# A change to a kernel

A Trainium2 kernel in raw Bass. Each change is traced through the code before it is run; then its result is given, and at the end why.

## The reference

~~~python
import jax, jax.numpy as jnp
from jax import lax
import numpy as np
D_MODEL = 1024
BATCH = 1
SEQ = 512
DEPTH = 1
GLA_HEADS = 4
GLA_QK = D_MODEL // 2
GLA_V = D_MODEL
GLA_DK = GLA_QK // GLA_HEADS
GLA_DV = GLA_V // GLA_HEADS
GLA_LOWRANK = 16
GLA_LOGIT_NORM = 16.0
HGRN_EXPAND = 128
HGRN_HEADS = D_MODEL // HGRN_EXPAND
HGRN_K = D_MODEL
HGRN_V = D_MODEL
HGRN_DV = HGRN_V // HGRN_HEADS
D_FF = ((8 * D_MODEL // 3 + 255) // 256) * 256
CONV_W = 3
CHUNK = 64
EPS = 1e-6
IN_SIZES = (GLA_QK, GLA_QK, GLA_V, GLA_V, GLA_LOWRANK,
            HGRN_K, HGRN_K, HGRN_V, HGRN_V, D_MODEL, D_MODEL)
D_IN = sum(IN_SIZES)
kernel_name = "hybrid_gla_hgrn2_convffn_adaln"
def rmsnorm(x, w):
    x32 = x.astype(jnp.float32)
    return x32 * lax.rsqrt(jnp.mean(x32 * x32, axis=-1, keepdims=True) + EPS) * w.astype(jnp.float32)
def chunk_gated_linear_attn(q, k, v, log_g, scale):
    B, T, H, dk = q.shape
    dv = v.shape[-1]
    N = T // CHUNK
    def blk(t):
        return t.astype(jnp.float32).reshape(B, N, CHUNK, H, t.shape[-1]).transpose(0, 3, 1, 2, 4)
    q, k, v, log_g = blk(q) * scale, blk(k), blk(v), blk(log_g)
    b = jnp.cumsum(log_g, axis=3)
    b_ref = b[..., CHUNK // 2 - 1:CHUNK // 2, :]
    b_last = b[..., -1:, :]
    causal = jnp.tril(jnp.ones((CHUNK, CHUNK), dtype=bool))
    scores = jnp.einsum('bhnik,bhnjk->bhnij', q * jnp.exp(b - b_ref), k * jnp.exp(b_ref - b))
    scores = jnp.where(causal, scores, 0.0)
    o_intra = jnp.einsum('bhnij,bhnjv->bhniv', scores, v)
    chunk_state = jnp.einsum('bhnjk,bhnjv->bhnkv', k * jnp.exp(b_last - b), v)
    chunk_decay = jnp.exp(b_last[..., 0, :])
    def step(S, inp):
        d, u = inp
        return d[..., None] * S + u, S
    _, S_prev = lax.scan(step, jnp.zeros((B, H, dk, dv), jnp.float32),
                         (jnp.moveaxis(chunk_decay, 2, 0), jnp.moveaxis(chunk_state, 2, 0)))
    S_prev = jnp.moveaxis(S_prev, 0, 2)
    o_inter = jnp.einsum('bhnik,bhnkv->bhniv', q * jnp.exp(b), S_prev)
    return (o_intra + o_inter).transpose(0, 2, 3, 1, 4).reshape(B, T, H, dv)
def token_mixer(h, w_in, w_gk2, b_gk2, gla_norm_w, lb, hgrn_norm_w, w_out):
    B, T, _ = h.shape
    proj = h @ w_in
    idx = np.cumsum(np.array(IN_SIZES))[:-1].tolist()
    gq, gk, gv, gg, glr, hq, hf, hi, hg, ma, mb = jnp.split(proj, idx, axis=-1)
    def heads(t, n):
        return t.reshape(B, T, n, t.shape[-1] // n)
    log_alpha = jax.nn.log_sigmoid((glr @ w_gk2 + b_gk2).astype(jnp.float32)) / GLA_LOGIT_NORM
    o_a = chunk_gated_linear_attn(heads(gq, GLA_HEADS), heads(gk, GLA_HEADS), heads(gv, GLA_HEADS),
                                  heads(log_alpha, GLA_HEADS), GLA_DK ** -0.5)
    y_a = (rmsnorm(o_a, gla_norm_w) * jax.nn.silu(heads(gg, GLA_HEADS))).reshape(B, T, GLA_V)
    sf = jax.nn.sigmoid(hf.astype(jnp.float32))
    f = lb + (1.0 - lb) * sf
    key = (1.0 - lb) * jax.nn.sigmoid(-hf.astype(jnp.float32))
    o_b = chunk_gated_linear_attn(heads(jax.nn.silu(hq), HGRN_HEADS), heads(key, HGRN_HEADS),
                                  heads(hi, HGRN_HEADS), heads(jnp.log(f), HGRN_HEADS), HGRN_EXPAND ** -0.5)
    y_b = (rmsnorm(o_b, hgrn_norm_w) * jax.nn.silu(heads(hg, HGRN_HEADS))).reshape(B, T, HGRN_V)
    merged = jax.nn.sigmoid(ma) * y_a + jax.nn.sigmoid(mb) * y_b
    return merged @ w_out
def conv_ffn(h, w_up, conv_w, conv_b, w_down):
    u = h @ w_up
    u = lax.conv_general_dilated(u, conv_w[:, None, :].astype(u.dtype), window_strides=(1,),
                                 padding=[(CONV_W - 1, 0)],
                                 dimension_numbers=('NWC', 'WIO', 'NWC'),
                                 feature_group_count=2 * D_FF) + conv_b
    gate, up = jnp.split(u, 2, axis=-1)
    return (jax.nn.silu(gate) * up) @ w_down
def setup_inputs(seed: int = 0) -> dict:
    key = jax.random.key(seed)
    ks = jax.random.split(key, 20)
    def nrm(k, shape, scale):
        return jax.random.normal(k, shape, jnp.float32) * scale
    return {
        "x": nrm(ks[0], (BATCH, SEQ, D_MODEL), 1.0),
        "c": nrm(ks[1], (BATCH, D_MODEL), 1.0),
        "w_ada": nrm(ks[2], (DEPTH, D_MODEL, 6 * D_MODEL), 0.5 * D_MODEL ** -0.5),
        "b_ada": nrm(ks[3], (DEPTH, 6 * D_MODEL), 0.02),
        "norm_mix_w": 1.0 + nrm(ks[4], (DEPTH, D_MODEL), 0.02),
        "w_in": nrm(ks[5], (DEPTH, D_MODEL, D_IN), D_MODEL ** -0.5),
        "w_gk2": nrm(ks[6], (DEPTH, GLA_LOWRANK, GLA_QK), GLA_LOWRANK ** -0.5),
        "b_gk2": nrm(ks[7], (DEPTH, GLA_QK), 0.1),
        "gla_norm_w": 1.0 + nrm(ks[8], (DEPTH, GLA_DV), 0.02),
        "hgrn_lb": nrm(ks[9], (DEPTH + 1, HGRN_K), 0.1),
        "hgrn_norm_w": 1.0 + nrm(ks[10], (DEPTH, HGRN_DV), 0.02),
        "w_out": nrm(ks[11], (DEPTH, D_MODEL, D_MODEL), D_MODEL ** -0.5),
        "norm_ffn_w": 1.0 + nrm(ks[12], (DEPTH, D_MODEL), 0.02),
        "w_up": nrm(ks[13], (DEPTH, D_MODEL, 2 * D_FF), D_MODEL ** -0.5),
        "conv_w": nrm(ks[14], (DEPTH, CONV_W, 2 * D_FF), CONV_W ** -0.5),
        "conv_b": nrm(ks[15], (DEPTH, 2 * D_FF), 0.02),
        "w_down": nrm(ks[16], (DEPTH, D_FF, D_MODEL), D_FF ** -0.5),
        "final_norm_w": 1.0 + nrm(ks[17], (D_MODEL,), 0.02),
    }
def reference(x, c, w_ada, b_ada, norm_mix_w, w_in, w_gk2, b_gk2, gla_norm_w, hgrn_lb,
              hgrn_norm_w, w_out, norm_ffn_w, w_up, conv_w, conv_b, w_down, final_norm_w):
    out_dtype = x.dtype
    lb_all = jnp.cumsum(jax.nn.softmax(hgrn_lb.astype(jnp.float32), axis=0), axis=0)
    c_act = jax.nn.silu(c.astype(jnp.float32))
    h_res = x
    for l in range(DEPTH):
        ada = c_act @ w_ada[l] + b_ada[l]
        sh_a, sc_a, g_a, sh_f, sc_f, g_f = [t[:, None, :] for t in jnp.split(ada, 6, axis=-1)]
        h = rmsnorm(h_res, norm_mix_w[l]) * (1.0 + sc_a) + sh_a
        h_res = h_res + g_a * token_mixer(h, w_in[l], w_gk2[l], b_gk2[l], gla_norm_w[l],
                                          lb_all[l], hgrn_norm_w[l], w_out[l])
        h = rmsnorm(h_res, norm_ffn_w[l]) * (1.0 + sc_f) + sh_f
        h_res = h_res + g_f * conv_ffn(h, w_up[l], conv_w[l], conv_b[l], w_down[l])
    return rmsnorm(h_res, final_norm_w).astype(out_dtype)
_drawn_inputs = setup_inputs
def setup_inputs(seed=0):
    import zlib
    import numpy as np
    out = dict(_drawn_inputs(seed))
    spreads = {}
    factors = {'b_ada': 2.736,
     'norm_mix_w': 8.0,
     'w_gk2': 2.728,
     'b_gk2': 8.0,
     'gla_norm_w': 27.145,
     'hgrn_lb': 8.0,
     'hgrn_norm_w': 22.985,
     'norm_ffn_w': 22.748,
     'conv_b': 21.99,
     'final_norm_w': 8.503}
    for name, (base, spread) in spreads.items():
        noise = np.random.default_rng([zlib.crc32(name.encode()), seed]).standard_normal(out[name].shape)
        drawn = base * np.exp(spread * noise) if base else spread * noise
        out[name] = __import__('jax').numpy.asarray(drawn.astype(out[name].dtype))
    for name, factor in factors.items():
        out[name] = (out[name] * factor).astype(out[name].dtype)
    return out
~~~

## The kernel

This version passes the check below. Parts that the changes do not touch are left out, as marked.

~~~python
from contextlib import ExitStack
import concourse.bass as bass
from concourse import mybir
F32 = mybir.dt.float32
F32R = mybir.dt.float32r
BF16 = mybir.dt.bfloat16
U32 = mybir.dt.uint32
ALU = mybir.AluOpType
ACT = mybir.ActivationFunctionType
P = 128
D = 1024
T = 512
KT = D // P
TT = T // P
# ... lines 15 to 24 left out
EPS = 1e-6
# ... lines 26 to 28 left out
HF, HI, HG, MA, MB = (HQ + i * D for i in range(1, 6))
# ... lines 30 to 36 left out
U_OUT = U_MIX + GROUPS * NU
U_UP = U_OUT + KT
U_DOWN = U_UP + 2 * FT
# ... lines 40 to 45 left out
B_PROJ, B_MISC, B_STATE, B_O = 0, 2, 4, 6
V_BANKS = (0, 1, 4, 5)
OUT_BANKS = (0, 1, 4, 5)
TAKE_AFTER = (0, 1, 3, 5)
# ... lines 50 to 89 left out
def build(nc, x, c, w_ada, b_ada, norm_mix_w, w_in, w_gk2, b_gk2, gla_norm_w, hgrn_lb, hgrn_norm_w,
          w_out, norm_ffn_w, w_up, conv_w, conv_b, w_down, final_norm_w, out):
    ctx = ExitStack()
    with ctx:
# ... lines 94 to 109 left out
        cols = sb("cols", [P, 64])
        eps_c, one_c = cols[:, 0:1], cols[:, 1:2]
        c_act = cols[:, 2:10]
        a_mix = cols[:, 10:18]
        lb, omlb = cols[:, 18:26], cols[:, 26:34]
        a_ffn = cols[:, 34:42]
        ssq, rst = cols[:, 45:49], cols[:, 49:53]
        qscale = cols[:, 53:54]
        frs = cols[:, 54:58]
# ... lines 119 to 132 left out
        x_tok = si("x_tok", [P, TT, D])
# ... lines 134 to 143 left out
        ada_w = sm("ada_w", [P, 2, D])
        ada_acc = sm("ada_acc", [P, D])
# ... lines 146 to 171 left out
        hres_tok = sf("hres_tok", [P, TT, D])
        conv = sf("conv", [P, 6, T])
        n_tmp = sf("n_tmp", [P, 2, T])
        rn2 = sf("rn2", [P, T])
        fw_b = sf("fw_b", [P, D])
        p0_hi = sf("p0_hi", [P, T], F32R)
        p0_lo = sf("p0_lo", [P, T], F32R)
        gf_b = sf("gf_b", [P, D])
        gf_dram = nc.dram_tensor("gf_dram", [D], F32, kind="Internal").ap()
        xT_dram = nc.dram_tensor("xT_saved_dram", [P, KT, T], F32, kind="Internal").ap()
        ps = ctx.enter_context(nc.psum_tensor("ps", [P, 8, T], F32))
# ... lines 183 to 266 left out
        ss2_done = sem("ss2_done")
        ha_made = sem("ha_made")
        rn2_step = sem("rn2_step")
        a_ffn_made = sem("a_ffn_made")
        n_made = sem("n_made")
        n_hi_made = sem("n_hi_made")
        n_lo_made = sem("n_lo_made")
# ... lines 274 to 307 left out
        def _(sp):
# ... lines 309 to 311 left out
            for i in range(PIECES):
                if i >= 2:
                    sp.wait_ge(ada0_summed, i - 1)
                for a in range(2):
                    c0 = a * D + 2 * i * P
# ... lines 317 to 326 left out
            def ada_loads(g, ms):
                for m in ms:
# ... lines 329 to 332 left out
                    sp.dma_start(ada_w[:, m % 2], wada_v[:, m, bass.ds(g * D + 2 * D, D)]
# ... lines 334 to 354 left out
            for j in range(KT):
                load(U_OUT + j, wout_v[:, :, j * P:(j + 1) * P], U_OUT + j - RAW + 1)
                if j == 5:
# ... lines 358 to 362 left out
                    sp.dma_start(fw_b[:], final_norm_w.rearrange("(a d) -> a d", a=1).to_broadcast([P, D])
                                 ).then_inc(fw_in, 16)
                if j == 7:
                    sp.wait_ge(gf_saved, 16)
                    sp.dma_start(gf_b[:], gf_dram.rearrange("(a d) -> a d", a=1).to_broadcast([P, D])
                                 ).then_inc(gf_in, 16)
            with sp.Fori(0, 7) as r:
                for m in range(6):
                    u = U_UP + m
                    load(u, wup_v[:, :, bass.ds(r * 3 * P + (m // 2) * P + (m % 2) * D_FF, P)],
                         r * 6 + u - RAW + 1)
            for m in range(2):
                u = U_UP + 42 + m
# ... lines 376 to 392 left out
        def _(pool):
# ... lines 394 to 415 left out
            def times_q(g, h, q):
                s = h % 2
                pool.wait_ge(exp_made, g * 15 + 5 * h + 4)
                pool.tensor_tensor(qs[:, s], qs[:, s], q, ALU.mult).then_inc(qq_made, 1)
                pool.wait_ge(exp_made, g * 15 + 5 * h + 5)
                pool.tensor_tensor(qe[:, s], qe[:, s], q, ALU.mult).then_inc(qq_made, 1)
            def gate_mul(g, j):
                n = S_A + j if j < TT else S_B + j - TT
                pool.wait_ge(taken_act, g * N_ACT + act_count(n))
                pool.tensor_tensor(sg[:, j % 2, 0:2 * P], sg[:, j % 2, 0:2 * P], sg[:, j % 2, 2 * P:T], ALU.mult
# ... lines 426 to 428 left out
                pool.tensor_tensor(gate[:, j], gate[:, j], sg[:, j % 2, 0:2 * P], ALU.mult).then_inc(gated, 1)
            def both(g, t):
                pool.wait_ge(y_made, g * 3 * TT + TT + 2 * t + 2)
                pool.tensor_tensor(gate[:, t], gate[:, t], gate[:, TT + t], ALU.add).then_inc(summed, 1)
# ... lines 433 to 450 left out
            with pool.Fori(0, 7) as r:
                for q in range(3):
                    pool.wait_ge(gate_made, r * 3 + q + 1)
                    pool.wait_ge(conv_made, r * 6 + 2 * q + 2)
                    pool.tensor_tensor(prod[:, bass.ds(r * 3 + q, 1), :].rearrange("p a t -> p (a t)"),
                                       conv[:, 2 * q], conv[:, 2 * q + 1], ALU.mult).then_inc(prod_made, 1)
            pool.wait_ge(gate_made, 22)
            pool.wait_ge(conv_made, 44)
            pool.tensor_tensor(prod[:, 21], conv[:, 0], conv[:, 1], ALU.mult).then_inc(prod_made, 1)
        @block.scalar
        def _(act):
# ... lines 462 to 484 left out
            act.activation(cols[:, 62:63], one_c, ACT.Sigmoid).then_inc(start_act, 1)
            act.wait_ge(c_turned, 1)
            act.activation(c_act, ps[:, 1, 0:KT], ACT.Sigmoid).then_inc(start_act, 1)
            act.activation(cols[:, 61:62], one_c, ACT.Sqrt).then_inc(start_act, 1)
# ... lines 489 to 499 left out
            act.activation(rst[:, :], rst[:, :], ACT.Sqrt).then_inc(start_act, 1)
# ... lines 501 to 515 left out
            for k in range(KT):
                act.wait_ge(xs_made, k + 1)
                act.activation(h_hi[:, k], xs[:, k % 2], ACT.Identity, bias=ada[:, k:k + 1]).then_inc(h_hi_made, 1)
                act.activation(h_full[:, k], xs[:, k % 2], ACT.Identity, bias=ada[:, k:k + 1]
# ... lines 520 to 525 left out
            act.activation(lbt[:, 1:3].rearrange("p a k -> p (a k)"), lbt[:, 1:3].rearrange("p a k -> p (a k)"),
                           ACT.Exp).then_inc(start_act, 1)
            act.wait_ge(lr_done, 1)
            act.activation(lrT[:, :], ps[:, B_MISC], ACT.Copy).then_inc(lr_taken, 1)
            def exps(g, h, inv):
# ... lines 531 to 536 left out
                act.activation(kp[:, s], d_last[:, s], ACT.Exp, scale=-inv).then_inc(exp_made, 1)
                act.activation(decay[:, h], bcum[:, s, CHUNK - 1::CHUNK], ACT.Exp, scale=inv).then_inc(exp_made, 1)
                act.activation(ks[:, s], d_ref[:, s], ACT.Exp, scale=-inv).then_inc(exp_made, 1)
                act.activation(qs[:, s], d_ref[:, s], ACT.Exp, scale=inv).then_inc(exp_made, 1)
                act.activation(qe[:, s], bcum[:, s], ACT.Exp, scale=inv).then_inc(exp_made, 1)
            def softplus(g):
# ... lines 543 to 545 left out
                act.activation(lg[:, 1], lg[:, 1], ACT.Exp, scale=-1.0).then_inc(soft_step, 1)
                act.wait_ge(soft_step, g * 3 + 2)
                act.activation(lg[:, 1], lg[:, 1], ACT.Ln, bias=one_c).then_inc(soft_step, 1)
# ... lines 549 to 561 left out
            def hgrn_rms(g):
# ... lines 563 to 570 left out
                act.activation(cols[:, 62:63], one_c, ACT.Sigmoid)
            def root(g, i, a, b, dv):
                act.wait_ge(sq_made, g * 12 + b)
                act.wait_ge(y_made, g * 12)
                act.activation(rn[:, a:b], rms[:, a:b], ACT.Ln, bias=eps_c, scale=SCALE2 / dv).then_inc(rms_made, 1)
                act.wait_ge(rms_made, g * 2 + i + 1)
                act.activation(rn[:, a:b], rn[:, a:b], ACT.Exp, scale=-0.5).then_inc(rn_made, 1)
# ... lines 578 to 591 left out
            def group(g, first, last):
                v0 = 0 if first else 2
                q0 = 4 if first else 0
                for n in range(NU):
# ... lines 596 to 599 left out
                    if n == 8:
                        for i in range(2):
                            act.wait_ge(sig_made, g * 4 + i + 1)
                            act.activation(lg[:, i], lg[:, i], ACT.Ln, bias=lb[:, bass.ds(g * 2 + i, 1)],
                                           scale=omlb[:, bass.ds(g * 2 + i, 1)]).then_inc(ln_made, 1)
# ... lines 605 to 607 left out
                    if n == 11:
                        exps(g, 2, 1.0)
                    for m in (HI_AT_FIRST if first else HI_AT).get(n, ()):
                        split_hi_g(g, m)
                    if n == 3 and not first:
                        take_merged(g - 1)
                    if n == 12:
                        take_kT(g, 1)
                        take_kT(g, 2)
                    if n == 13:
                        gla_rms(g)
                    if n == 16:
                        hgrn_rms(g)
                    if last and n == 17:
                        merged_hi_early()
                    act.wait_ge(proj_done, g * NU + U_MIX + n + 1)
                    bank = ps[:, V_BANKS[n] if first and n < 4 else B_PROJ + (U_MIX + n) % 2]
                    if v0 <= n < v0 + 4:
                        act.activation(v[:, n - v0], bank, ACT.Copy).then_inc(taken_act, 1)
                    elif n == q0:
                        act.wait_ge(qq_made, g * 6)
                        act.activation(qry[:, 1], bank, ACT.Copy).then_inc(taken_act, 1)
                    elif n == q0 + 1:
                        act.wait_ge(kk_made, g * 6)
                        act.activation(key[:, 1], bank, ACT.Copy).then_inc(taken_act, 1)
                    elif n in (6, 7):
                        i = n - 6
                        if i == 0:
                            act.wait_ge(la_made, g + 1)
                            act.wait_ge(scan_made, g * 3 + 1)
                        else:
                            act.wait_ge(kk_made, g * 6 + 2)
                        act.activation(lg[:, i], bank, ACT.Sigmoid).then_inc(sig_made, 1)
                        act.activation(key[:, i], bank, ACT.Sigmoid, scale=-1.0).then_inc(taken_act, 1)
                    elif S_HQ <= n < S_B:
                        act.wait_ge(qq_made, g * 6 + 2)
                        act.activation(qry[:, n - S_HQ], bank, ACT.Sigmoid).then_inc(sig_made, 1)
                    else:
                        j = n - S_A if n < S_HQ else n - S_B + TT
                        if last and n == NU - 1:
                            merged_hi_late(0, 2)
                        if not first or j >= 2:
                            act.wait_ge(gated, g * 2 * TT + j - 1)
                        act.activation(sg[:, j % 2], bank, ACT.Sigmoid).then_inc(taken_act, 1)
            group(0, True, False)
            with act.Fori(1, GROUPS - 1) as g:
                group(g, False, False)
            group(GROUPS - 1, False, True)
            merged_hi_late(2, 6)
            def split_u(u):
                split_hi(u, 16 * raw_count(u), u - 5)
            split_hi(U_OUT + 2, 16 * raw_count(U_OUT + 2), U_OUT)
            split_hi(U_OUT + 3, 16 * raw_count(U_OUT + 3), U_OUT)
            act.wait_ge(mt_done, GROUPS * TT)
            for k in (6, 7):
# ... lines 663 to 682 stand in the diff
                               ).then_inc(n_hi_made, 1)
            split_u(U_UP + 4)
            split_u(U_UP + 5)
            def conv_unit(r, m):
                u = U_UP + m
                if not (isinstance(r, int) and m < 2):
                    split_hi(u + AHEAD, (r * 2 + raw_count(u + AHEAD)) * 16, r * 6 + u + AHEAD - 5)
                ch = r * 3 + (m // 2) + (m % 2) * FT
                act.wait_ge(proj_done, r * 6 + u + 1)
                act.activation(conv[:, m], ps[:, m], ACT.Identity, bias=vecs[:, bass.ds(ch + V_CONVB, 1)],
                               scale=vecs[:, bass.ds(ch + V_TAP2, 1)]).then_inc(conv_a, 1)
            def silu_unit(r, m):
                act.wait_ge(conv_made, r * 6 + m + 1)
                act.activation(conv[:, m], conv[:, m], ACT.Silu).then_inc(gate_made, 1)
            for m in range(6):
                conv_unit(0, m)
                if m % 2:
                    silu_unit(0, m - 1)
            with act.Fori(1, 7) as r:
                for m in range(6):
                    act.wait_ge(prod_made, r * 3 + m // 2 - 2)
                    conv_unit(r, m)
                    if m % 2:
                        silu_unit(r, m - 1)
            def prod_hi(r, f, free, dst=None):
                act.wait_ge(prod_made, r * 6 + f + 1)
                act.wait_ge(proj_done, free)
                act.activation(dst if dst is not None else h_hi[:, f % 6], prod[:, bass.ds(r * 6 + f, 1), :].rearrange("p a t -> p (a t)"),
                               ACT.Copy).then_inc(p_hi_made, 1)
            act.wait_ge(prod_made, 19)
            for m in range(2):
                u = U_UP + 42 + m
                split_hi(u + AHEAD, 16 * raw_count(u + AHEAD), u + AHEAD - 5)
                if m == 1:
                    prod_hi(0, 0, 0, p0_hi[:])
                act.wait_ge(proj_done, u + 1)
                ch = 21 + m * FT
                act.activation(conv[:, m], ps[:, m], ACT.Identity, bias=vecs[:, V_CONVB + ch:V_CONVB + ch + 1],
                               scale=vecs[:, V_TAP2 + ch:V_TAP2 + ch + 1]).then_inc(conv_a, 1)
            act.wait_ge(conv_made, 43)
            act.activation(conv[:, 0], conv[:, 0], ACT.Silu).then_inc(gate_made, 1)
            for f in range(1, AHEAD):
                prod_hi(0, f, U_DOWN)
            with act.Fori(0, 3) as r:
                for m in range(6):
                    u = U_DOWN + m + AHEAD
                    split_hi(u, (r * 2 + raw_count(u)) * 16, r * 6 + u - 5)
                    prod_hi(r, m + AHEAD, r * 6 + max(u - 5, U_DOWN))
            act.activation(cols[:, 62:63], one_c, ACT.Sqrt).then_inc(start_act, 1)
            for t in range(TT):
                for half in range(2):
                    act.wait_ge(fin_step, 4 * t + 2 * half + 2)
                    act.activation(prod[:, half], hres_tok[:, t, half * T:(half + 1) * T], ACT.Square,
                                   accum_out=fss[:, 2 * t + half:2 * t + half + 1]).then_inc(fsq_made, 1)
                act.wait_ge(frs_made, 2 * t + 2)
                act.activation(frs[:, t:t + 1], frs[:, t:t + 1], ACT.Sqrt, scale=float(D)).then_inc(fsq_made, 1)
                act.wait_ge(fsq_made, 3 * t + 3)
                if t < TT - 1:
                    act.wait_ge(fin_weighed, 2 * t + 2)
                    weighed = prod[:, 4 + 2 * t:6 + 2 * t].rearrange("p a b -> p (a b)")
                    act.activation(weighed, weighed, ACT.Copy, scale=frs[:, t:t + 1]
                                   ).then_inc(fin_made, 1)
                else:
                    act.wait_ge(fin_weighed, 2 * t + 1)
                    act.activation(prod[:, 4 + 2 * t], prod[:, 4 + 2 * t], ACT.Copy, scale=frs[:, t:t + 1]
                                   ).then_inc(fin_last_act, 1)
        @block.vector
        def _(dve):
# ... lines 751 to 757 left out
            dve.memset(cols[:, 0:1], EPS).then_inc(cols_made, 1)
            dve.memset(cols[:, 1:2], 1.0).then_inc(cols_made, 1)
            dve.memset(qscale, float(SCALE2) ** 0.5).then_inc(cols_made, 1)
            dve.wait_ge(start_act, 2)
            dve.tensor_tensor(c_act, ps[:, 1, 0:KT], c_act, ALU.mult).then_inc(start_dve, 1)
            dve.wait_ge(start_dve, 1)
            dve.tensor_copy(c_rep[:], c_act.unsqueeze(2).to_broadcast([P, KT, 32])).then_inc(c_rep_made, 1)
            def ada0_finish(i):
# ... lines 766 to 769 left out
                dve.tensor_tensor(part(ada[:, 0:16]),
                                  ps[:, 3, 0:P].rearrange("p (a b c) -> p a b c", b=2, c=32)[:, :, :, 0],
                                  part(vecs[:, V_BADA:V_BADA + 16]), ALU.add).then_inc(ada0_made, 1)
                dve.wait_ge(ada0_made, 2 * i + 1)
                dve.scalar_tensor_tensor(out=a_mix[:, k0:k0 + 2], in0=ada[:, 8 + k0:10 + k0], scalar=1.0,
                                         in1=vecs[:, V_NMIX + k0:V_NMIX + k0 + 2],
                                         op0=ALU.add, op1=ALU.mult).then_inc(ada0_made, 1)
                dve.wait_ge(ada0_made, 2 * i + 2)
            def x_scaled(k):
# ... lines 779 to 781 left out
                dve.scalar_tensor_tensor(out=xs[:, k % 2], in0=xT[:, k], scalar=a_mix[:, k:k + 1], in1=rb[:],
                                         op0=ALU.mult, op1=ALU.mult).then_inc(xs_made, 1)
            def h_rest(k):
                dve.wait_ge(h_hi_made, k + 1)
                dve.scalar_tensor_tensor(out=h_lo[:, k], in0=xs[:, k % 2], scalar=ada[:, k:k + 1],
                                         in1=h_hi[:, k].bitcast(F32), op0=ALU.add, op1=ALU.subtract
# ... lines 788 to 793 left out
            for t in range(TT):
                if t == TT - 1:
                    dve.wait_ge(start_act, 7)
                    dve.tensor_scalar(rst, ssq, 1.0 / D, EPS, ALU.mult, ALU.add).then_inc(start_dve, 1)
                    dve.wait_ge(start_dve, 2)
                    dve.reciprocal(rst, rst).then_inc(start_dve, 1)
# ... lines 800 to 803 left out
            for t in range(TT):
                dve.tensor_scalar(h_full[:, 7, t * P:(t + 1) * P], ident[:], rst[:, t:t + 1], None,
                                  ALU.mult).then_inc(rdiag_made, 1)
# ... lines 807 to 832 left out
            dve.tensor_tensor(lbt[:, 3], lbt[:, 1], lbt[:, 2], ALU.add).then_inc(start_dve, 1)
            dve.wait_ge(start_dve, 7)
            dve.reciprocal(lbt[:, 4], lbt[:, 3]).then_inc(start_dve, 1)
            dve.wait_ge(start_dve, 8)
            dve.tensor_tensor(lb, lbt[:, 1], lbt[:, 4], ALU.mult).then_inc(start_dve, 1)
            dve.wait_ge(start_dve, 9)
            dve.tensor_scalar(omlb, lb, -1.0, 1.0, ALU.mult, ALU.add).then_inc(start_dve, 1)
            dve.wait_ge(gk2_in, 4 * 16)
            def decays(g, h, b):
# ... lines 842 to 846 left out
                dve.tensor_tensor_scan(bcum[:, b], scan_mask[:], src, 0.0, ALU.mult, ALU.add).then_inc(scan_made, 1)
# ... lines 848 to 852 left out
            def times_k(g, h):
                s = h % 2
                for i, e in enumerate((kp, ks)):
                    dve.wait_ge(exp_made, g * 15 + 5 * h + (1, 3)[i])
                    if h == 0:
                        ins = dve.tensor_tensor(e[:, s], e[:, s], key[:, 1], ALU.mult)
                    else:
                        ins = dve.scalar_tensor_tensor(out=e[:, s], in0=key[:, h - 1],
                                                       scalar=omlb[:, bass.ds(g * 2 + (h - 1), 1)], in1=e[:, s],
                                                       op0=ALU.mult, op1=ALU.mult)
                    ins.then_inc(kk_made, 1)
            def mask_scores(g, h):
# ... lines 865 to 867 left out
                dve.memset(cols[:, 63:64], 0.0)
                dve.copy_predicated(sT[:, h % 2], causal[:].bitcast(U32).unsqueeze(1).to_broadcast([P, TT, P]),
                                    ps[:, MISC_S[h]].rearrange("p (t i) -> p t i", i=P)).then_inc(sT_made, 1)
            def states(g, w):
# ... lines 872 to 874 left out
                for i in range(NCH - 1):
# ... lines 876 to 880 left out
                    else:
                        dve.wait_ge(state_made, g * GROUP_STATES + 7 * w + i)
                        ins = dve.scalar_tensor_tensor(out=state[:, i, side], in0=state[:, i - 1, side],
                                                       scalar=decay[:, w, i:i + 1], in1=u,
                                                       op0=ALU.mult, op1=ALU.add)
                    ins.then_inc(state_made, 1)
            def silu(g, i):
                dve.wait_ge(sig_made, g * 4 + 2 + i + 1)
                dve.tensor_tensor(qry[:, i], ps[:, B_PROJ + (U_MIX + S_HQ + i) % 2], qry[:, i], ALU.mult
                                  ).then_inc(taken_dve, 1)
            def weigh(g, n):
                dve.wait_ge(taken_act, g * N_ACT + act_count(n))
                bank = ps[:, B_PROJ + (U_MIX + n) % 2, 0:2 * P]
                if n < S_HQ:
                    dve.wait_ge(mt_done, g * TT)
                    ins = dve.tensor_tensor(gate[:, n - S_A], bank, gnw_b[:], ALU.mult)
                else:
                    dve.wait_ge(summed, g * TT)
                    ins = dve.tensor_tensor(gate[:, TT + n - S_B].rearrange("p (a b) -> p a b", b=P),
                                            bank.rearrange("p (a b) -> p a b", b=P),
                                            hnw_b[:].unsqueeze(1).to_broadcast([P, 2, P]), ALU.mult)
                ins.then_inc(taken_dve, 1)
            def gla_y(g, t):
                dve.wait_ge(rn_made, g * 2 + 1)
                dve.wait_ge(gated, g * 2 * TT + t + 1)
                dve.scalar_tensor_tensor(out=gate[:, t], in0=ps[:, B_O + t // 2, (t % 2) * 2 * P:(t % 2 + 1) * 2 * P],
                                         scalar=rn[:, t:t + 1], in1=gate[:, t], op0=ALU.mult, op1=ALU.mult
                                         ).then_inc(y_made, 1)
            def hgrn_y(g, t):
                dve.wait_ge(rn_made, g * 2 + 2)
                dve.wait_ge(gated, g * 2 * TT + TT + t + 1)
                for w in range(2):
                    i = TT * (w + 1) + t
                    part = gate[:, TT + t, w * P:(w + 1) * P]
                    dve.scalar_tensor_tensor(out=part, in0=ps[:, O_B[t], w * P:(w + 1) * P], scalar=rn[:, i:i + 1],
                                             in1=part, op0=ALU.mult, op1=ALU.mult).then_inc(y_made, 1)
            def ada_rows(g, m):
                dve.wait_ge(ada_in[m % 2], (g * 4 + m // 2 + 1) * 16)
                if m == 0:
                    dve.wait_ge(ada_summed, g)
                    ins = dve.tensor_scalar(ada_acc[:], ada_w[:, 0], c_act[:, 0:1], None, ALU.mult)
                else:
                    dve.wait_ge(ada_used, g * KT + m)
                    ins = dve.scalar_tensor_tensor(out=ada_acc[:], in0=ada_w[:, m % 2], scalar=c_act[:, m:m + 1],
                                                   in1=ada_acc[:], op0=ALU.mult, op1=ALU.add)
                ins.then_inc(ada_used, 1)
            def gla_z(g):
                dve.wait_ge(z_done, g + 1)
                dve.tensor_scalar(lg[:, 0], ps[:, MISC_Z], vecs[:, bass.ds(g + V_BGK, 1)], None, ALU.add
# ... lines 930 to 940 left out
            def group(g, first, last):
# ... lines 942 to 946 left out
                for n in range(NU):
# ... lines 948 to 962 left out
                    if first and n == 7:
                        dve.wait_ge(nw_in, 32)
                        for w_b in (gnw_b, hnw_b):
                            dve.tensor_scalar(w_b[:], w_b[:], qscale, None, ALU.mult).then_inc(nw_made, 1)
                        dve.wait_ge(nw_made, 2)
                    if n == (6 if first else 5):
                        dve.wait_ge(taken_act, g * N_ACT + act_count(5 if first else 1))
                        times_k(g, 0)
                    if n == 8:
                        mask_scores(g, 0)
                    if n == 9:
                        decays(g, 1, 1)
                    if n == 10:
                        decays(g, 2, 0)
                    if n == 11:
                        times_k(g, 1)
                        times_k(g, 2)
                    if n == 14:
                        states(g, 2)
                        for t in range(TT):
                            gla_y(g, t)
                    rows_at = ADA_ROWS_FIRST if first else ADA_ROWS
                    if n in rows_at:
                        ada_rows(g, rows_at.index(n))
                    if n == 17:
                        dve.wait_ge(ada_summed, g + 1)
                        dve.tensor_tensor(ada[:, bass.ds(g * 8 + 16, 8)], ps[:, B_STATE + 1, 3 * P:3 * P + 8],
                                          vecs[:, bass.ds(g * 8 + V_BADA + 16, 8)], ALU.add).then_inc(ada_made, 1)
                    if last and n == NU - 1:
                        for k in range(6):
                            dve.wait_ge(m_hi_made, k + 1)
                            dve.tensor_tensor(h_lo[:, k, 0:EARLY], merged[:, k, 0:EARLY],
                                              h_hi[:, k, 0:EARLY].bitcast(F32), ALU.subtract).then_inc(m_lo_made, 1)
                        merged_lo_late(0, 2, 7)
                    if S_HQ <= n < S_B:
                        silu(g, n - S_HQ)
                    elif n >= S_A:
                        weigh(g, n)
                    if n == 16:
                        for t in range(TT - 1):
                            hgrn_y(g, t)
            group(0, True, False)
            with dve.Fori(1, GROUPS - 1) as g:
                group(g, False, False)
            group(GROUPS - 1, False, True)
            merged_lo_late(2, 6, 8)
            hgrn_y(GROUPS - 1, TT - 1)
            split_lo(U_OUT + 2, U_OUT + 3)
            split_lo(U_OUT + 3, U_OUT + 4)
            for k in (6, 7):
                dve.wait_ge(m_hi_made, k + 3)
                dve.tensor_tensor(h_lo[:, k], ps[:, B_STATE + k - 6], h_hi[:, k].bitcast(F32), ALU.subtract
                                  ).then_inc(m_lo_made, 1)
            split_lo(U_OUT + 4, U_OUT + 5)
            split_lo(U_OUT + 5, U_OUT + 6)
# ... lines 1018 to 1023 stand in the diff
                dve.tensor_copy(hres_tok[:, t].rearrange("p (a b) -> p a b", a=2),
                                ps[:, B_O - 2 * (t % 2):B_O - 2 * (t % 2) + 2]).then_inc(ht_made, 1)
            for j in range(KT):
                dve.wait_ge(proj_done, U_OUT + max(j, 1) + 1)
                dve.scalar_tensor_tensor(out=hres[:, j], in0=ps[:, OUT_BANKS[j % 4]],
                                         scalar=ada[:, 16 + j:17 + j], in1=hres[:, j],
                                         op0=ALU.mult, op1=ALU.add).then_inc(hres_made, 1)
                if j >= 2:
                    dve.wait_ge(sq2_made, j)
                    if j >= 3:
# ... lines 1034 to 1040 stand in the diff
                    dve.wait_ge(n_lo_made, k - 1)
                dve.tensor_tensor(n_tmp[:, k % 2], prod[:, KT + k], rn2[:], ALU.mult).then_inc(n_made, 1)
            n_scaled(0)
            for k in range(KT):
                if k < KT - 1:
                    n_scaled(k + 1)
                dve.wait_ge(n_hi_made, k + 1)
# ... lines 1048 to 1055 stand in the diff
                ch = r * 3 + (m // 2) + (m % 2) * FT if end is None else end + (m % 2) * FT
                dve.wait_ge(conv_a, r * 6 + b + 1)
                dve.scalar_tensor_tensor(out=conv[:, m, 1:T], in0=ps[:, m, 0:T - 1],
                                         scalar=vecs[:, bass.ds(ch + V_TAP1, 1)], in1=conv[:, m, 1:T],
                                         op0=ALU.mult, op1=ALU.add).then_inc(conv_b_, 1)
                dve.wait_ge(conv_b_, r * 6 + b + 1)
                dve.scalar_tensor_tensor(out=conv[:, m, 2:T], in0=ps[:, m, 0:T - 2],
                                         scalar=vecs[:, bass.ds(ch + V_TAP0, 1)], in1=conv[:, m, 2:T],
                                         op0=ALU.mult, op1=ALU.add).then_inc(conv_made, 1)
            def up_round(r, first):
                for m in range(6):
                    u = U_UP + m + AHEAD
                    if not (first and m < 2):
                        split_lo(u, r * 6 + u + 1)
                    taps(r, m, m, None)
            up_round(0, True)
            with dve.Fori(1, 7) as r:
                up_round(r, False)
            def prod_lo(r, f, lo=None, hi=None):
                dve.wait_ge(p_hi_made, r * 6 + f + 1)
                if lo is None:
                    lo, hi = h_lo[:, f % 6], h_hi[:, f % 6]
                dve.tensor_tensor(lo, prod[:, bass.ds(r * 6 + f, 1), :].rearrange("p a t -> p (a t)"),
                                  hi.bitcast(F32), ALU.subtract).then_inc(p_lo_made, 1)
            for m in range(2):
                u = U_UP + 42 + m + AHEAD
                split_lo(u, u + 1)
                if m == 1:
                    prod_lo(0, 0, p0_lo[:], p0_hi[:])
                taps(0, m, 42 + m, 21)
            for f in range(1, AHEAD):
                prod_lo(0, f)
            with dve.Fori(0, 3) as r:
                for m in range(6):
                    u = U_DOWN + m + AHEAD
                    split_lo(u, r * 6 + u + 1)
                    prod_lo(r, m + AHEAD)
            dve.wait_ge(gf_in, 16)
            dve.wait_ge(fw_in, 16)
            dve.wait_ge(ht_made, TT)
            for t in range(TT):
                for half in range(2):
                    d = slice(half * T, (half + 1) * T)
                    y = prod[:, 2 + half]
                    i = 4 * t + 2 * half
                    dve.wait_ge(y_done, 2 * t + half + 1)
                    dve.tensor_tensor(y, ps[:, 2 * t + half], gf_b[:, d], ALU.mult).then_inc(fin_step, 1)
                    dve.wait_ge(fin_step, i + 1)
                    dve.tensor_tensor(hres_tok[:, t, d], hres_tok[:, t, d], y, ALU.add).then_inc(fin_step, 1)
                    dve.wait_ge(fin_step, i + 2)
                    dve.tensor_tensor(prod[:, 4 + 2 * t + half], hres_tok[:, t, d], fw_b[:, d], ALU.mult
                                      ).then_inc(fin_weighed, 1)
                dve.wait_ge(fsq_made, 3 * t + 2)
                dve.tensor_scalar(frs[:, t:t + 1], fss[:, 2 * t:2 * t + 1], fss[:, 2 * t + 1:2 * t + 2], EPS * D,
                                  ALU.add, ALU.add).then_inc(frs_made, 1)
                dve.wait_ge(frs_made, 2 * t + 1)
                dve.reciprocal(frs[:, t:t + 1], frs[:, t:t + 1]).then_inc(frs_made, 1)
            dve.wait_ge(fin_weighed, 2 * TT)
            dve.wait_ge(fsq_made, 3 * TT)
            dve.tensor_scalar(prod[:, 5 + 2 * t], prod[:, 5 + 2 * t], frs[:, t:t + 1], None, ALU.mult
                              ).then_inc(fin_last_dve, 1)
        @block.tensor
        def _(pe):
# ... lines 1119 to 1167 left out
            def low_rank_part(half):
                for k in range(4 * half, 4 * half + 4):
                    pe.wait_ge(h_full_made, k + 1)
                    j = 32 * (k % 4)
                    last = pe.matmul(ps[j:j + 32, B_MISC], w_lr[:, k], h_full[:, k], start=half == 0, stop=half == 1)
# ... lines 1173 to 1293 left out
                        low_rank(g)
                        merged_turn(g - 1)
                    if n == 7:
                        pe.wait_ge(z_made, g + 1)
                        turn(g, 0)
                        score(g, 0)
                    if n == 8:
                        chunk_states(g, 0)
                    if n == 10:
                        outputs(g, (0,))
                    if n == 11:
                        pe.wait_ge(kT_made, g * 3 + 1)
                        turn(g, 1)
                        pe.wait_ge(sT_made, g * 3 + 1)
                        turn(g, 2)
                    if n == 12:
                        chunk_states(g, 1)
                    if n == 13:
                        chunk_states(g, 2)
                    if n == 14:
                        pe.wait_ge(kT_made, g * 3 + 3)
                        score(g, 1)
                        score(g, 2)
                    if n == 15:
                        outputs(g, (1, 2))
                    if n == 16:
                        pe.wait_ge(ada_used, g * KT + KT)
                        pe.wait_ge(state_made, g * GROUP_STATES + 21)
                        for m in range(KT):
                            last = pe.matmul(ps[:, B_STATE + 1, 3 * P + m:3 * P + m + 1], ada_acc[:, m * P:(m + 1) * P],
                                             ones[:, 0:1], start=True, stop=True)
                        last.then_inc(ada_summed, 1)
            group(0, True)
            with pe.Fori(1, GROUPS) as g:
                group(g, False)
            def interleaved(u0, banks, ready, counts, between):
                pe.wait_ge(lo_made, u0 + len(banks))
                for k in range(KT):
                    if k in (2, 4):
                        between(k)
                    pe.wait_ge(ready, counts[k])
                    for i, bank in enumerate(banks):
                        s = slot(u0 + i)
                        last = three(ps[:, bank], [((w_hi[:, s, k], w_lo[:, s, k]), (h_hi[:, k], h_lo[:, k]))],
                                     start=k == 0, stop=k == KT - 1)
                        if k == KT - 1:
                            last.then_inc(proj_done, 1)
            pe.wait_ge(taken_act, GROUPS * N_ACT)
            pe.wait_ge(taken_dve, GROUPS * N_DVE)
            interleaved(U_OUT, OUT_BANKS[:2], m_lo_made, M_LO, lambda k: merged_turn(GROUPS - 1) if k == 4 else None)
            for j in range(2, KT):
                pe.wait_ge(lo_made, U_OUT + j + 1)
                if j >= 4:
                    pe.wait_ge(hres_made, j - 3)
                unit(U_OUT + j, OUT_BANKS[j % 4]).then_inc(proj_done, 1)
# ... lines 1349 to 1355 stand in the diff
                for k in range(KT):
                    last = pe.transpose(ps[:, B_O - 2 * (t % 2) + k // 4, (k % 4) * P:(k % 4 + 1) * P],
                                        hres[:, k, t * P:(t + 1) * P], ident[:])
                last.then_inc(ht_done, 1)
# ... lines 1360 to 1374 stand in the diff
            with pe.Fori(1, 7) as r:
                for m in range(6):
                    pe.wait_ge(conv_made, r * 6 + m - 5)
                    up_unit(r, m, m).then_inc(proj_done, 1)
            for m in range(2):
                pe.wait_ge(conv_made, 42 + m - 5)
                up_unit(0, m, 42 + m).then_inc(proj_done, 1)
            def down(a_hi, a_lo, u, t, half, start=False, stop=False):
                s = slot(u)
                tok = slice(t * P, (t + 1) * P)
                cols_ = slice(4 * half, 4 * half + 4)
                return three(ps[:, 2 * t + half].rearrange("p (a b) -> p a b", b=P),
                             [((a_hi[:, tok], a_lo[:, tok]),
                               (w_hi[:, s, cols_], w_lo[:, s, cols_]))], start=start, stop=stop)
            pe.wait_ge(ht_made, TT)
            pe.wait_ge(lo_made, U_DOWN + 1)
            pe.wait_ge(p_lo_made, 1)
            pe.wait_ge(conv_made, 42)
            for t in (3, 1, 2, 0):
                if t == 0:
                    pe.wait_ge(conv_made, 2 * FT)
                for half in range(2):
                    last = down(p0_hi, p0_lo, U_DOWN, t, half, start=True)
            last.then_inc(proj_done, 1)
            def down_unit(r, m):
                pe.wait_ge(lo_made, r * 6 + U_DOWN + m + 1)
                pe.wait_ge(p_lo_made, r * 6 + m + 1)
                for t in range(TT):
                    for half in range(2):
                        last = down(h_hi[:, m % 6], h_lo[:, m % 6], U_DOWN + m, t, half)
                last.then_inc(proj_done, 1)
            with pe.Fori(0, 2) as r:
                for m in range(1, 7):
                    down_unit(r, m)
            for f in range(13, LAST):
                down_unit(0, f)
            pe.wait_ge(lo_made, U_END)
            pe.wait_ge(p_lo_made, FT)
            for t in range(TT):
                for half in range(2):
                    for f in range(LAST, FT):
                        last = down(h_hi[:, f % 6], h_lo[:, f % 6], U_DOWN + f, t, half, stop=f == FT - 1)
                    last.then_inc(y_done, 1)
_INS = ["x", "c", "w_ada", "b_ada", "norm_mix_w", "w_in", "w_gk2", "b_gk2", "gla_norm_w", "hgrn_lb",
        "hgrn_norm_w", "w_out", "norm_ffn_w", "w_up", "conv_w", "conv_b", "w_down", "final_norm_w"]
def kernel(**inputs):
    import numpy as np
    import concourse.bacc as bacc
    from concourse.bass_utils import run_bass_kernel_spmd as run
    nc = bacc.Bacc("TRN2", target_bir_lowering=False, num_devices=1)
    arrays, args = {}, []
    for name in _INS:
        a = np.ascontiguousarray(inputs[name])
        arrays[f"in_{name}_dram"] = a
        args.append(nc.dram_tensor(f"in_{name}_dram", a.shape, mybir.dt.from_np(a.dtype), kind="ExternalInput").ap())
    out = nc.dram_tensor("out_dram", (1, T, D), F32, kind="ExternalOutput").ap()
# ... lines 1431 to 1433 left out
~~~

## The check

Each version is built for the chip and then run in the instruction-level simulator with its race detector on. The run must end, and the outputs must be finite and agree with the reference within bounds. A version can fail by a data race, a semaphore race, a deadlock, NaN or inf, wrong values, a read of memory that it has not written, or a refusal by the build. The simulator fills memory that was never written with NaN and refuses most reads of bytes that still belong to an earlier tile.

## Change 1, to the kernel above

~~~diff
--- before.py
+++ after.py
@@ -663,20 +663,15 @@
                 act.activation(h_hi[:, k], ps[:, B_STATE + k - 6], ACT.Copy).then_inc(m_hi_made, 1)
             split_hi(U_OUT + 4, 16 * raw_count(U_OUT + 4), U_OUT)
             split_hi(U_OUT + 5, 16 * raw_count(U_OUT + 5), U_OUT)
-            act.activation(cols[:, 62:63], one_c, ACT.Ln).then_inc(start_act, 1)
             for j in range(KT):
                 act.wait_ge(hres_made, j + 1)
                 if j >= 3:
                     act.wait_ge(sq2_summed, j - 2)
                 act.activation(n_tmp[:, j % 2] if j else rn2[:], hres[:, j], ACT.Square).then_inc(sq2_made, 1)
-                act.wait_ge(a_ffn_made, 1)
+                act.wait_ge(a_ffn_made, 2)
                 act.activation(prod[:, KT + j], hres[:, j], ACT.Copy, scale=a_ffn[:, j:j + 1]).then_inc(ha_made, 1)
                 if 1 <= j < KT - 1:
                     split_u(U_OUT + j + 5)
-            act.wait_ge(ss2_done, 1)
-            act.activation(rn2[:], ps[:, B_MISC], ACT.Ln, bias=eps_c, scale=1.0 / D).then_inc(rn2_step, 1)
-            act.wait_ge(rn2_step, 1)
-            act.activation(rn2[:], rn2[:], ACT.Exp, scale=-0.5).then_inc(rn2_step, 1)
             for k in range(KT):
                 act.wait_ge(n_made, k + 1)
                 act.activation(h_hi[:, k], n_tmp[:, k % 2], ACT.Identity, bias=ada[:, 24 + k:25 + k]
@@ -1018,6 +1013,8 @@
             dve.wait_ge(ada_made, GROUPS)
             dve.scalar_tensor_tensor(out=a_ffn, in0=ada[:, 32:40], scalar=1.0, in1=vecs[:, V_NFFN:V_NFFN + 8],
                                      op0=ALU.add, op1=ALU.mult).then_inc(a_ffn_made, 1)
+            dve.wait_ge(a_ffn_made, 1)
+            dve.tensor_scalar(a_ffn, a_ffn, float(D) ** 0.5, None, ALU.mult).then_inc(a_ffn_made, 1)
             dve.wait_ge(xT_back, 16)
             def take_token_major(t):
                 dve.wait_ge(ht_done, t + 1)
@@ -1034,7 +1031,11 @@
                         dve.wait_ge(sq2_summed, j - 2)
                     dve.tensor_tensor(rn2[:], rn2[:], n_tmp[:, (j - 1) % 2], ALU.add).then_inc(sq2_summed, 1)
                     split_lo(U_OUT + j + 4, U_OUT + j + 5)
-            dve.wait_ge(rn2_step, 2)
+            for t in range(TT - 1):
+                take_token_major(t)
+            dve.wait_ge(ss2_done, 1)
+            dve.tensor_scalar(rn2[:], ps[:, B_MISC], EPS * D, -0.5, ALU.add, ALU.mult).then_inc(rn2_step, 1)
+            dve.wait_ge(rn2_step, 1)
             dve.wait_ge(ha_made, KT)
             def n_scaled(k):
                 if k >= 2:
@@ -1048,8 +1049,8 @@
                 dve.scalar_tensor_tensor(out=h_lo[:, k], in0=n_tmp[:, k % 2], scalar=ada[:, 24 + k:25 + k],
                                          in1=h_hi[:, k].bitcast(F32), op0=ALU.add, op1=ALU.subtract
                                          ).then_inc(n_lo_made, 1)
-                if k in TAKE_AFTER:
-                    take_token_major(TAKE_AFTER.index(k))
+                if k == 1:
+                    take_token_major(TT - 1)
             split_lo(U_UP + 4, U_UP + 5)
             split_lo(U_UP + 5, U_UP + 6)
             def taps(r, m, b, end):
@@ -1349,7 +1350,7 @@
             def token_major(t):
                 if t == 0:
                     pe.wait_ge(y_made, 12 * GROUPS)
-                if t == 1:
+                if t < 2:
                     pe.wait_ge(hres_made, KT)
                 if t >= 2:
                     pe.wait_ge(ht_made, t - 1)
@@ -1360,15 +1361,16 @@
             pe.wait_ge(sq2_summed, KT - 2)
             pe.wait_ge(sT_made, 3 * GROUPS)
             pe.matmul(ps[:, B_MISC], ones[:], rn2[:], start=True, stop=False)
+            token_major(0)
             pe.wait_ge(sq2_made, KT)
             pe.matmul(ps[:, B_MISC], ones[:], n_tmp[:, (KT - 1) % 2], start=False, stop=True).then_inc(ss2_done, 1)
-            for t in range(2):
+            for t in range(1, TT):
                 token_major(t)
             def up_unit(r, m, b):
                 pe.wait_ge(lo_made, r * 6 + U_UP + b + 1)
                 return unit(U_UP + m, m)
             pe.wait_ge(rn2_step, 1)
-            interleaved(U_UP, range(4), n_lo_made, range(1, KT + 1), lambda k: token_major(1 + k // 2))
+            interleaved(U_UP, range(4), n_lo_made, range(1, KT + 1), lambda k: None)
             pe.wait_ge(ht_made, TT)
             for m in (4, 5):
                 up_unit(0, m, m).then_inc(proj_done, 1)
~~~

### Trace

1. The diff, in order.
 - ACT: the dummy `Ln` (a `start_act` increment) goes; the wait on `a_ffn_made` rises to 2; the two-step `Ln`/`Exp` producing `rn2` from bank `B_MISC` goes, along with the `ss2_done` wait and two `rn2_step` increments.
 - DVE: `a_ffn` is multiplied in place by `float(D) ** 0.5`, second `a_ffn_made` increment.
 - DVE: before the scaling loop come `take_token_major(0..2)`, a wait on `ss2_done`, and a `tensor_scalar` from `ps[:, B_MISC]` into `rn2` with `EPS * D, -0.5, ALU.add, ALU.mult`; wait on `rn2_step` is 1.
 - DVE: the last take moves to `k == 1`.
 - PE: `t < 2` waits `hres_made`; `token_major(0)` sits between the two sum matmuls, 1 to 3 follow, and `interleaved` gets an empty callback.

2. `a_ffn`. The first DVE op increments `a_ffn_made` to 1, DVE waits 1, and the in-place multiply brings it to 2. ACT reads `a_ffn[:, j:j + 1]` only after 2. Does DVE block before it? Its wait before these is `ada_made >= GROUPS`, with no dependence on ACT's `ha_made`. The value is now norm weight × (1 + scale) × 32. The in-place read is covered by the wait on 1.

3. `start_act`. The removed increment was late. The printed DVE waits on it are 2 and 7, early in the kernel; the other late increment is the `Sqrt` preload before the finish, and no printed wait follows it. No printed wait loses its count.

4. The sum of squares. ACT writes `rn2` at j=0 and `n_tmp[:, j % 2]` afterwards. DVE adds for j=2..7, six increments, matching `pe.wait_ge(sq2_summed, KT - 2)` = 6. The square for j=7 is in `n_tmp[:, 1]`, fed to PE after `sq2_made >= 8`. The group in bank 2 opens with `start=True`, then `token_major(0)` writes banks 6 and 7, then the group closes in bank 2. Can a transpose disturb the open group? The Trainium skill on PSUM says the written bits are cleared only in the 2 KiB bank the output lies in, so banks 6 and 7 leave bank 2 alone.

5. Transpose banks. t=0 and t=2 use `B_O` = 6,7; t=1 and t=3 use 4,5. `OUT_BANKS[j % 4]` puts j=2,3,6,7 in 4 and 5, read by DVE for `hres`; t<2 waits `hres_made >= 8`, so those reads are done. t=2 waits `ht_made >= 1`, t=3 waits 2. DVE takes 0, 1, 2 after `ht_done` 1, 2, 3. Each bank pair is copied out before it is rewritten. `token_major(0)` also waits for all `y_made`, which covers earlier readers of 6 and 7.

6. Is there a cycle? PE t=0 needs `hres_made` 8, given in the DVE loop before any take. PE then needs `sq2_made` 8 from ACT, whose j=7 square needs `hres_made` 8 and `sq2_summed` 5, both from the DVE loop. ACT also needs the `split_u` waits, on loads and released slots, with j=1..6 of the same loop unchanged. PE t=2 needs take 0, t=3 needs take 1, and DVE waits for `ht_done` 3 and then `ss2_done`, which PE raised before t=1. Then `rn2_step` 1 frees PE. Take 3 after k=1 needs `ht_done` 4, issued by PE before `interleaved`. That take comes after the k=1 `n_lo_made`, and PE waits for `ht_made` 4 only after `interleaved`. It progresses.

7. Bank 2 and `rn2` hand-over. DVE reads bank 2 after `ss2_done`, raised by the second matmul; the Trainium skill on TensorE says matmuls complete in program order, so the first matmul's read of `rn2` is over too, and overwriting `rn2` is safe. PE writes banks 0 to 3 in `interleaved` only after `rn2_step >= 1`, which the DVE op gives on completion. Banks 0, 1 were emptied by `hres_made` 8. Banks 4, 5 of `up_unit(0, 4/5)` wait for `ht_made` 4. One PSUM input and two immediates into an fp32 SBUF buffer is legal on the Vector engine.

8. `n_tmp`. `n_scaled(0)` overwrites `n_tmp[:, 0]`, last read by the DVE add at j=7. `n_scaled(1)` overwrites `n_tmp[:, 1]`, read by the second matmul and ordered through `ss2_done`. `ha_made >= KT` covers `prod[:, KT + k]`. For k≥2 the wait on `n_lo_made >= k - 1` still stands.

9. `hres_tok` is written a little earlier. Its shared region cannot be laid out from printed lines; the first take follows `ht_done` 1, hence all output projections and all `y_made`. Nothing printed is still reading mixer buffers then.

10. The arithmetic of `rn2`. Before: `Ln(ss / D + EPS)` then `Exp(-0.5 * ...)`, that is (ss/D + EPS)^-0.5. With 32 folded into `a_ffn`, the matching factor must be (ss + EPS·D)^-0.5, since 32·(ss + EPS·D)^-0.5 equals the old one. The new line has `ALU.add, ALU.mult` with -0.5: it gives -0.5·(ss + EPS·D). Does any later op turn this into a power? `n_scaled` multiplies `prod[:, KT + k]` by `rn2`, and ACT adds `ada[:, 24 + k]`. Nothing between does. With ss = 4096 the right factor is 1/64 = 0.0156, and the line yields about -2048: wrong sign, off by about 10^5.

11. Does that surface as inf? Taking `hres` near 3, ss is about 10^4, `a_ffn` near 23·32 = 730, so the normed values reach about 10^7. The convolved halves are near 10^7, their product about 10^14, after the down projection about 10^13 to 10^14. The squares for the final norm reach about 10^28, summed over 1024 about 10^31, below 3·10^38; its reciprocal stays normal. `Silu` of a huge negative tends to zero. Everything stays finite, and the final norm rescales the output to ordinary size with the FFN term swamping `hres`.

12. Weighing. The orderings in steps 2 to 9 close on printed waits. The certain fault on every schedule is step 10: a multiplication by -0.5 where an inverse square root is needed. Overflow is a small chance by step 11. The forecast is finite output that differs from the reference.

Verdict before the run: it gives wrong values (chance of passing: 2 in 100).

### Result

The version produced NaN or inf.

~~~text
NonfiniteError: dt.float32@hres_tok_set:[[4096, 128], [1, 512]]_acted has 52286 nonfinite elements, 79.7821044921875%
~~~

## Trying a fix

Step 10 found this fault in the `rn2` line. The message counts 52286 nonfinite elements, 79.78% of one 128 by 512 half of `hres_tok`, likely its `Square`: step 11's small `hres` estimate was too low. The second operation must be a power with exponent -0.5.

~~~diff
--- before.py
+++ after.py
@@ -1035,5 +1035,5 @@
                 take_token_major(t)
             dve.wait_ge(ss2_done, 1)
-            dve.tensor_scalar(rn2[:], ps[:, B_MISC], EPS * D, -0.5, ALU.add, ALU.mult).then_inc(rn2_step, 1)
+            dve.tensor_scalar(rn2[:], ps[:, B_MISC], EPS * D, -0.5, ALU.add, ALU.pow).then_inc(rn2_step, 1)
             dve.wait_ge(rn2_step, 1)
             dve.wait_ge(ha_made, KT)
~~~

The line now yields (ss + EPS·D) to the power -0.5, which the factor 32 in `a_ffn` completes to the old normalisation. The base is positive, so no NaN arises, and no wait or count changes. The main risk is that the power operation is refused or is named otherwise; a smaller one is a fault in the moved `take_token_major` calls over shared storage that the nonfinite values hid. Both look small. Chance of passing: 90 in 100.

The patched version was refused by the build.

~~~text
DOES NOT COMPILE: (TensorScalarPtr: I-3179)Source Kernel "kernel:"File "kernel.py",line 1037 [INTERNAL_ERROR] [NCC_IXCG864] ISA check failed
 6# 0x00005626AF0DE59B in bin/walrus_driver
[cut]
~~~

### A second try, on top of the first

The first cause was right about the arithmetic, but its patch fell short: the build refuses the instruction. The message reports a failed ISA check, NCC_IXCG864, for the TensorScalarPtr at line 1037 of the kernel, and counting down the change's hunk puts the `rn2` `tensor_scalar` there. Its only patched token is the power operation, so that is likely what the check rejects; the message, cut after its stack, names no operand. The Vector engine must therefore leave the root to another unit. The kernel already builds inverse roots for `rst` and `frs` from an addition, a `reciprocal` and an ACT `Sqrt`. The same three steps give (ss + EPS·D) to the power -0.5, keep the factor 32 in `a_ffn`, and leave `Ln` and `Exp` out. Each in-place step needs its own `rn2_step` count.

~~~diff
--- before.py
+++ after.py
@@ -673,4 +673,6 @@
                 if 1 <= j < KT - 1:
                     split_u(U_OUT + j + 5)
+            act.wait_ge(rn2_step, 2)
+            act.activation(rn2[:], rn2[:], ACT.Sqrt).then_inc(rn2_step, 1)
             for k in range(KT):
                 act.wait_ge(n_made, k + 1)
@@ -1035,6 +1037,8 @@
                 take_token_major(t)
             dve.wait_ge(ss2_done, 1)
-            dve.tensor_scalar(rn2[:], ps[:, B_MISC], EPS * D, -0.5, ALU.add, ALU.pow).then_inc(rn2_step, 1)
+            dve.tensor_scalar(rn2[:], ps[:, B_MISC], EPS * D, None, ALU.add).then_inc(rn2_step, 1)
             dve.wait_ge(rn2_step, 1)
+            dve.reciprocal(rn2[:], rn2[:]).then_inc(rn2_step, 1)
+            dve.wait_ge(rn2_step, 3)
             dve.wait_ge(ha_made, KT)
             def n_scaled(k):
~~~

All operations used have printed precedents. PE still waits for `rn2_step` 1, after which bank 2 is free; the second and third increments follow the first, so that wait cannot be filled by them. ACT reaches its wait without needing `n_made`, so no cycle forms. The remaining risk is a fault in the moved `take_token_major` calls, hidden by the earlier failures, or a left-out wait on `rn2_step`. Chance of passing: 90 in 100.

The patched version passed the check.

The pass confirms that a true inverse root closes the fault; the patched version was not run on a chip. It cures the fault and keeps the factor in `a_ffn`, the epsilon addition on the Vector engine and the earlier takes. It gives up the change's aim of freeing ACT from the root: `n_scaled(0)` again waits for ACT, through `rn2_step` 3. No run tested the added lines singly. The refusal covers one form of one instruction, so the second try's "must therefore leave the root to another unit" says more than the message shows.

## Why change 1 failed

The rule is from the code: the factor beside the 32 in `a_ffn` must be `(ss + EPS * D)` to the power -0.5. Before the change, ACT's `Ln` followed by `Exp` with scale -0.5 supplied the root.

The nonfinite class comes from fp32's range. Let r be the rms of `hres`. Then `rn2` is about -512 r². With `a_ffn` near 32 · 22.7 = 730, the normed values are about 3.7e5 r³, and the gated product grows as their square, about 1.4e11 r⁶.

From the printed input factors r is roughly 40, so the FFN term is around 1e20 to 1e21. That is finite, but its square exceeds fp32's 3.4e38; values above 1.8e19 suffice. The overflow most likely arises in the final `ACT.Square`. The size of r is an estimate, not run.

A chip would also compute wrong numbers: the instruction itself asks for the product.

The runs add a second rule: the build refused the same Vector `tensor_scalar` once its second operation was `ALU.pow`.

The trace in hindsight. Step 10 found the faulty line and forecast wrong values. Step 11 chose the wrong class: "Taking `hres` near 3, ss is about 10^4" was assumed, never derived.

The reference shows otherwise. `norm_mix_w` is scaled by 8, so the gate logits have rms near 8 and `silu` gives about 5.6. `gla_norm_w` at 27.145 lifts `y_a` to about 150, and `hgrn_norm_w` at 22.985 lifts `y_b` to about 130. After the sigmoids, the merge and `w_out` the rms is near 140. A modulation `g_a` of about 0.3 leaves `hres` near 40. The sixth power of 40/3 is about 5.6e6, which moves step 11's 10^13 to 10^14 up to about 1e20, past the square's limit.

Step 12 then called overflow "a small chance" on that figure. The patched version passed with the change's takes and PE order left as they were, which agrees with steps 2 to 9.

To carry over. When an inverse square root is replaced by another operation, check that the new operations together compute that power and that the build accepts each of them on its engine. Before choosing between wrong values and inf, carry the magnitude from the test's actual input factors through every product and the final square.
